# Hybrid block: top-k sparse attention plus decayed linear branch, gated merge

A Trainium2 kernel in raw Bass, and a series of changes to it. Each change is traced through the code, then its result is given.

The kernel normalises x on DVE and transposes it on PE, then walks 43 projection units, each cut into four quarters called places, with side jobs (index scores, top-k rounds, attention, decay branch) assigned to places by `plan` and `round_plan`. Weights arrive by DMA into raw slots, Act rounds each slot into a high part (`hi_made`), and Pool or DVE subtracts to form the low part (`lo_by_pool`, `lo_by_dve`), so that PE can multiply split operands. Projections accumulate in the two `pj` banks, while side jobs take turns on the `tr`, `qb` and `ob` banks. Eight gate and branch chunks and nine output units follow. Every engine runs its own unrolled program, and counting semaphores order engines against each other and, where an engine's queue order is not enough, against its own earlier instructions.

## The inputs

The reference program's inputs, by name, type and shape:

~~~text
x: float32 [1, 512, 1024]
norm_g: float32 [1, 1024]
w_in: float32 [1, 1024, 7768]
conv_w: float32 [1, 4, 1024]
conv_b: float32 [1, 1024]
b_igate: float32 [1, 4]
b_fgate: float32 [1, 4]
head_norm_g: float32 [1, 512]
w_branch_a: float32 [1, 512, 1024]
w_branch_b: float32 [1, 512, 1024]
w_out: float32 [1, 1024, 1024]
final_norm_g: float32 [1024]
~~~

## The kernel

This version passes the check below. Parts that the changes do not touch are left out, as marked.

~~~python
from contextlib import ExitStack
import concourse.bass as bass
from concourse import mybir
ALU = mybir.AluOpType
ACT = mybir.ActivationFunctionType
F32 = mybir.dt.float32
F32R = mybir.dt.float32r
P = 128
D_MODEL = 1024
SEQ = 512
CHUNK = 64
EPS = 1e-6
A_HEADS, A_DIM = 8, 64
IDX_HEADS, IDX_DIM = 16, 64
B_HEADS, B_DIM = 4, 128
CONV_WIDTH = 4
TOPK = min(256, SEQ // 4)
ROPE_THETA = 500000.0
ROT = A_DIM // 4
HALF = ROT // 2
WIDTH = 512
TILES = SEQ // P
KT = D_MODEL // P
KW = WIDTH // P
SIZES = (("aq", 512), ("ak", 512), ("av", 512), ("az", 512), ("iq", 1024), ("ik", 64), ("iw", 16),
         ("bq", 512), ("bk", 512), ("bv", 512), ("bz", 512), ("bo", 512), ("bi", 4), ("bf", 4),
         ("ga", 1024), ("gb", 1024))
COL = {}
N_IN = 0
# ... lines 30 to 32 left out
SMALL_A = IDX_DIM + IDX_HEADS
SMALL = SMALL_A + 2 * B_HEADS
GROUPS = ("iq0", "iq1", "aq", "ak", "bq", "bk", "bv", "av", "bo", "bz", "az")
GROUP_COL = {"iq0": COL["iq"], "iq1": COL["iq"] + WIDTH, **{n: COL[n] for n in GROUPS[2:]}}
CHAN_GROUPS = ("bq", "bk")
UNITS = [("small", 0)] + [(g, j) for g in GROUPS for j in ((3, 2, 1) if g in ("iq0", "iq1") else range(TILES))]
UNIT = {u: n for n, u in enumerate(UNITS)}
N_IQ = 6
STAGED = [u for u in UNITS if u[0] in ("iq0", "iq1", "aq", "ak")]
SLOT = 1024
N_SMALL_SLOTS = 1
GATE0 = N_SMALL_SLOTS + 4 * len(GROUPS)
OUT0 = GATE0 + 3 * KT
N_SLOTS = OUT0 + KT
DVE_SLOTS = (0, OUT0 + 2, OUT0 + 4, OUT0 + 6, OUT0 + 7)
RAW = 3
LAST_PLACE = OUT0 + KT - 2
LATE0 = OUT0 + KT - 3
SPLIT = 7
RELUS = 4
def group_slot(g):
    return N_SMALL_SLOTS + 4 * GROUPS.index(g)
SCORES = [(i, h) for i in (3, 2, 1) for h in range(IDX_HEADS)]
ATTN = [(i, h) for i in range(TILES) for h in range(A_HEADS)]
def first_quarter(g):
    return 4 * [u[0] for u in UNITS].index(g)
def score_place(s):
    return first_quarter("iq1") + 4 + (4 * s) // 5
def attn_place(s):
    return first_quarter("bo") + 7 + s
SPLIT_AT = {attn_place(A_HEADS * i - 6) if i else attn_place(-3): i for i in range(TILES)}
def plan():
    at = {}
    def put(p, *job):
        at.setdefault(p, []).append(job)
    first = {g: first_quarter(g) for g in GROUPS}
    put(first["iq0"], "small_tok")
    put(first["iq0"] + 3, "ik_chan")
    put(first["iq0"] + 8, "gate_rows", 1)
    put(first["iq0"] + 8, "gate_rows", 0)
    put(first["iq1"] + 3, "gate_cols")
    for n, u in enumerate(STAGED):
        put(4 * UNIT[u] + 4 + 2, "stage_chan", n)
    for s in range(len(SCORES)):
        put(score_place(s), "score", s)
    for h in range(B_HEADS):
        p = first["av"] + 4 * h
        put(p, "decay_rows", h)
        put(p, "qk_b", h, 0)
        put(p + 1, "qk_b", h, 1)
        put(p + 2, "qk_b", h, 2)
        put(p + 3, "qk_b", h, 3)
        for i in range(TILES):
            put(p + 4 + i, "pv_b", h, i)
    for p in range(len(ATTN) + 4):
        q = attn_place(p)
        if p >= 4:
            put(q, "pv_a", p - 4)
        if 2 <= p < len(ATTN) + 2:
            put(q, "probs_chan", p - 2)
        if p < len(ATTN):
            put(q, "qk_a", p)
    for j in range(TILES):
        put(first["bz"] + 4 * j + 7, "out_b_chan", j)
        if j < TILES - 1:
            put(first["az"] + 4 * j + 6, "out_a_chan", j)
    return at, first
SIDE, FIRST = plan()
OUT_UNITS = [(i, s, slice(s * WIDTH, (s + 1) * WIDTH)) for i in range(TILES) for s in range(2)][:-1] + \
    [(TILES - 1, 1, slice(WIDTH, WIDTH + WIDTH // 2)), (TILES - 1, 2, slice(WIDTH + WIDTH // 2, 2 * WIDTH))]
LAST_SIDE = ("out_a_chan", TILES - 1)
RING_OF = {"small_tok": "tr", "ik_chan": "tr", "gate_rows": "tr", "gate_cols": "tr", "stage_chan": "tr",
           "decay_rows": "tr", "probs_chan": "tr", "out_a_chan": "tr", "out_b_chan": "tr",
           "score": "q", "qk_b": "q", "qk_a": "q", "pv_b": "o", "pv_a": "o"}
def fills():
# ... lines 108 to 122 left out
BANK, BEFORE, ORDER = fills()
OUT_ORDER = sorted([("out_a_chan", j) for j in range(TILES)] + [("out_b_chan", j) for j in range(TILES)],
                   key=ORDER.get)
ROUNDS = TOPK // 8
def round_plan():
    at = {}
    start = score_place(IDX_HEADS - 1) + 1
    place = start
    for r in range(ROUNDS):
        at.setdefault(place, []).append((3, r))
        place += 4 if first_quarter("ak") <= place < first_quarter("bq") else 2
    pairs = place
    assert pairs > score_place(len(SCORES) - 1)
    for r in range(ROUNDS):
        at.setdefault(pairs + 3 * r, []).append((2, r))
        at.setdefault(pairs + 3 * r, []).append((1, r))
    return at
TOPK_AT = round_plan()
NO_KEY = -3.0e38
TAKEN = -3.3e38
BETWEEN = -3.15e38
MASKED = -1.0e30
def hybrid_kernel(nc, x, norm_g, w_in, conv_w, conv_b, b_igate, b_fgate, head_norm_g,
                  w_branch_a, w_branch_b, w_out, final_norm_g, ident_d, rope_d, out):
    ctx = ExitStack()
    with ctx:
        def sem(name):
            return ctx.enter_context(nc.semaphore(name))
        top = [(nc.sbuf_base + 31) // 32 * 32]
        def zone(size):
            at = top[0]
            top[0] += size
            return at
        def at(name, shape, dt, offset):
            return nc.alloc_sbuf_tensor_at(name, shape, dt, offset=offset)
# ... lines 158 to 177 left out
        def const(name, shape, dt=F32):
            size = 4
            for n in shape[1:]:
                size *= n
            t = at(name, shape, dt, o[0])
            o[0] += (size + 31) // 32 * 32
            assert o[0] <= z_const + 4096
            return t
# ... lines 186 to 218 left out
        PACKED = P * TILES * (TILES + 1) // 2
# ... lines 220 to 244 left out
        U_LEN = SEQ + CONV_WIDTH
# ... lines 246 to 270 left out
        pj = [ctx.enter_context(nc.psum_tensor(f"pj{b}", [P, WIDTH], F32)) for b in range(2)]
        tr = [ctx.enter_context(nc.psum_tensor(f"tr{b}", [P, WIDTH], F32)) for b in range(2)]
        qb = [ctx.enter_context(nc.psum_tensor(f"qb{b}", [P, WIDTH], F32)) for b in range(2)]
        ob = [ctx.enter_context(nc.psum_tensor(f"ob{b}", [P, WIDTH], F32)) for b in range(2)]
        start_banks = [pj[0], pj[1], tr[0], tr[1], qb[0], qb[1], ob[0], ob[1]]
        BANKS = {"tr": tr, "q": qb, "o": ob}
        x_in = [sem(f"x_in{j}") for j in range(TILES)]
        const_in = sem("const_in")
        late_in = sem("late_in")
        norm_row_in = sem("norm_row_in")
        final_row_in = sem("final_row_in")
        x_again_in = sem("x_again_in")
        raw_in = [sem(f"raw_in{r}") for r in range(RAW + N_SLOTS - LATE0)]
# ... lines 284 to 307 left out
        en_made = sem("en_made")
        rotated = sem("rotated")
        part_hi_made = sem("part_hi_made")
        part_lo_made = sem("part_lo_made")
        q_a_turned = sem("q_a_turned")
        q_hi_made = sem("q_hi_made")
        q_lo_made = sem("q_lo_made")
        q_doubled = sem("q_doubled")
        relu_made = sem("relu_made")
        relu_used = sem("relu_used")
        conv_done = sem("conv_done")
        qk_b_ready = sem("qk_b_ready")
        decay_made = sem("decay_made")
        decay_cut = sem("decay_cut")
# ... lines 322 to 327 left out
        probs_made = sem("probs_made")
        probs_t_made = sem("probs_t_made")
        o_a_made = sem("o_a_made")
        b_var_made = sem("b_var_made")
        b_root = sem("b_root")
        zg_scaled = sem("zg_scaled")
        b_normed = sem("b_normed")
        gated_made = sem("gated_made")
        o_hi = sem("o_hi")
        o_lo = sem("o_lo")
        pad_made = sem("pad_made")
        eps_made = sem("eps_made")
        sig_made = sem("sig_made")
        sig_used = sem("sig_used")
        branch_full = sem("branch_full")
        branch_free = sem("branch_free")
        merged = sem("merged")
        m_hi_made = sem("m_hi_made")
        m_lo_made = sem("m_lo_made")
        y_added = sem("y_added")
        y_squared = sem("y_squared")
        y_ms = sem("y_ms")
# ... lines 350 to 359 left out
        def slot_pos(n):
            if n < GATE0:
                return n % SPLIT
            if n < OUT0:
                return (GATE0 + 3 * ((n - GATE0) // 3 % 2) + (n - GATE0) % 3) % SPLIT
            if n == LAST_PLACE:
                return SPLIT
            return (n - OUT0 + GATE0 + 6 - (n > LAST_PLACE)) % SPLIT
        def split_slot(n):
            p = slot_pos(n)
            return (w_last[0][:, :], w_last[1][:, :]) if p == SPLIT else (w_hi[:, p, :], w_lo[:, p, :])
        def raw_place(n):
            return n % RAW if n < LATE0 else RAW + n - LATE0
        def raw_slot(n):
            return w_raw[:, n % RAW, :] if n < LATE0 else w_late[n - LATE0][:, :]
        def slot_before(n):
            for m in range(n - 1, -1, -1):
                if slot_pos(m) == slot_pos(n):
                    return m
            return None
        def out_bank(m):
            return (len(UNITS) + 2 * KT + m) % 2
        def wait_lo(eng, n):
            if n in DVE_SLOTS:
                eng.wait_ge(lo_by_dve, DVE_SLOTS.index(n) + 1)
            else:
                eng.wait_ge(lo_by_pool, sum(1 for m in range(n + 1) if m not in DVE_SLOTS))
        def remainder(eng, n):
            eng.wait_ge(hi_made, n + 1)
            m = slot_size(n)
            hi, lo = split_slot(n)
            eng.tensor_tensor(lo[:, 0:m], raw_slot(n)[:, 0:m], hi[:, 0:m].bitcast(F32), ALU.subtract).then_inc(lo_by_dve if n in DVE_SLOTS else lo_by_pool, 1)
        def slot_size(n):
            return KT * SMALL if n == 0 else SLOT
        def bank_of(job):
            return BANKS[RING_OF[job[0]]][BANK[job]]
        def wait_full(eng, job):
            eng.wait_ge(side_done, ORDER[job] + 1)
        def wait_read(eng, job):
            kind = job[0]
            if kind == "small_tok":
                eng.wait_ge(small_copied, 1)
            elif kind == "ik_chan":
                eng.wait_ge(ik_lo_made, 1)
            elif kind == "gate_rows":
                eng.wait_ge(rows_read, 2 - job[1])
            elif kind == "gate_cols":
                eng.wait_ge(gate_tok_made, 1)
            elif kind == "stage_chan":
                if STAGED[job[1]][0] == "aq":
                    eng.wait_ge(q_a_turned, job[1] - N_IQ + 1)
                else:
                    eng.wait_ge(part_lo_made, 2 * part_unit(job) + 2)
            elif kind == "score":
                eng.wait_ge(relu_made, job[1] + 1)
            elif kind == "decay_rows":
                eng.wait_ge(decay_cut, (job[1] + 1) * TILES)
            elif kind == "qk_b":
                eng.wait_ge(sp_made, job[1] * TILES + job[2] + 1)
            elif kind == "pv_b":
                eng.wait_ge(cell_made, job[1] * TILES + job[2] + 1)
            elif kind == "qk_a":
                eng.wait_ge(z_made, job[1] + 1)
            elif kind == "probs_chan":
                eng.wait_ge(probs_t_made, job[1] + 1)
            elif kind == "pv_a":
                eng.wait_ge(o_a_made, ATTN[job[1]][0] + 1)
            else:
                eng.wait_ge(o_lo, OUT_ORDER.index(job) + 1)
        def wait_unit_read(eng, u):
            if u >= len(UNITS) + 2 * KT:
                eng.wait_ge(y_added, u - len(UNITS) - 2 * KT + 1)
            elif u >= len(UNITS):
                eng.wait_ge(sig_made, u - len(UNITS) + 1)
            elif UNITS[u][0] == "bo":
                eng.wait_ge(gate_t_made, UNITS[u][1] + 1)
            elif UNITS[u][0] in ("bz", "az"):
                eng.wait_ge(zt_made, u - UNIT[("bz", 0)] + 1)
            else:
                eng.wait_ge(unit_out, u + 1)
        def wait_slot_used(eng, n):
            if n < N_SMALL_SLOTS:
                eng.wait_ge(unit_full, 1)
            elif n < GATE0:
                g, q = divmod(n - N_SMALL_SLOTS, 4)
                if q < 3:
                    eng.wait_ge(slot_used, 3 * g + q + 1)
                else:
                    eng.wait_ge(unit_full, max(u for u, v in enumerate(UNITS) if v[0] == GROUPS[g]) + 1)
            elif n < OUT0:
                c, q = divmod(n - GATE0, 3)
                if q < 2:
                    eng.wait_ge(unit_full, len(UNITS) + 2 * c + q + 1)
                else:
                    eng.wait_ge(branch_full, 2 * c + 2)
# ... lines 455 to 464 left out
        def part_unit(job):
            return job[1] if job[1] < N_IQ else job[1] - TILES
        def unit_slots(u):
            g, j = UNITS[u]
            if g == "small":
                return []
            n = group_slot(g) + 4
            if g in ("iq0", "iq1"):
                return {3: [n, n + 1], 2: [n + 2], 1: [n + 3]}[j]
            if g == "az":
                return [n + j] if j < 3 else []
            return [n + j]
        def slots_quarter(u):
            if u == UNIT[("iq0", 3)]:
                return 0
            return 1 if u + 1 < len(UNITS) and UNITS[u + 1][0] != UNITS[u][0] else -1
        @block.sync
        def _(sp):
# ... lines 483 to 516 left out
            for n in range(LATE0):
# ... lines 518 to 528 left out
                if n == group_slot("bo"):
                    sp.wait_ge(relu_used, len(SCORES))
                    sp.dma_start(norm_b_row[:, :], head_norm_g.partition_broadcast(P)).then_inc(norm_row_in, 16)
            wait_slot_used(sp, OUT0 - 2)
            sp.dma_start(x_again[:, :, :], x_t).then_inc(x_again_in, 16)
            sp.wait_ge(branch_full, 2 * KT)
# ... lines 535 to 541 left out
        def raw_count(n):
            def dmas(m):
                return 2 if m == 0 or (GATE0 <= m < OUT0 and (m - GATE0) % 3 == 2) else 1
            return 16 * sum(dmas(m) for m in range(n + 1) if raw_place(m) == raw_place(n))
        @block.gpsimd
        def _(pool):
            pool.memset(one_col[:, :], 1.0)
            pool.memset(eps_col[:, 0:1], EPS)
            pool.memset(eps_col[:, 1:2], 4 * EPS).then_inc(eps_made, 1)
            pool.memset(mask0, 0.0).then_inc(pool_step, 1)
            pool.wait_ge(pool_step, 1)
            pool.memset(mask0[0:CHUNK, CHUNK:P], MASKED)
            pool.memset(conv_in[:, :, 0:CONV_WIDTH], 0.0).then_inc(pad_made, 1)
            def side(p):
                for job in SIDE.get(p, []):
                    if job[0] == "qk_b":
                        h, j = job[1:]
                        e = h * TILES + j
                        pool.wait_ge(decay_made, e + 1)
                        d = decay[:, e % 2, 0:P]
                        pool.affine_select(out=d, in_=d, compare_op=ALU.is_ge, fill=0.0, base=0,
                                           pattern=[[1, P]], channel_multiplier=-1).then_inc(decay_cut, 1)
            for n in range(N_SMALL_SLOTS, N_SMALL_SLOTS + 4):
                remainder(pool, n)
            for u, (g, j) in enumerate(UNITS):
                if slots_quarter(u) < 0:
                    for n in unit_slots(u):
                        remainder(pool, n)
                for q in range(4):
                    side(4 * u + q)
                    if q == slots_quarter(u):
                        for n in unit_slots(u):
                            remainder(pool, n)
                if (g, j) == ("bq", 0):
                    wait_full(pool, ("score", len(SCORES) - 1))
                    pool.memset(v_b[:, :, :, B_DIM:B_DIM + 1], 1.0).then_inc(v_ones_made, 1)
                if g == "bz":
                    if j == 0:
                        pool.wait_ge(norm_row_in, 16)
                    pool.wait_ge(zt_made, j + 1)
                    pool.tensor_tensor(gated[:, j % 2, :], gated[:, j % 2, :], norm_b_row[:, :], ALU.mult)\
                        .then_inc(zg_scaled, 1)
            for c in range(KT):
                for n in range(GATE0 + 3 * (c + 1), GATE0 + 3 * (c + 2)):
                    if n not in DVE_SLOTS:
                        remainder(pool, n)
                if c == KT - 1:
                    for n in range(OUT0 + 3, N_SLOTS):
                        if n not in DVE_SLOTS:
                            remainder(pool, n)
                pool.wait_ge(m_hi_made, c + 1)
                pool.tensor_tensor(m_lo[:, c, :], prod[:, c % 2, 0, :], m_hi[:, c, :].bitcast(F32), ALU.subtract)\
                    .then_inc(m_lo_made, 1)
        @block.scalar
        def _(act):
            steps = [0]
            def link(ins):
                steps[0] += 1
                ins.then_inc(act_step, 1)
                act.wait_ge(act_step, steps[0])
            act.dma_start(ident[:, :], ident_d).then_inc(const_in, 16)
            act.dma_start(norm_col[:, :], norm_g).then_inc(const_in, 16)
            act.wait_ge(eps_made, 1)
            link(act.activation(rstd[:, 0:1], eps_col[:, 0:1], ACT.Sqrt))
            for j in range(TILES):
# ... lines 607 to 610 left out
                act.activation(rstd[:, j:j + 1], sumsq[:, j:j + 1], ACT.Sqrt, bias=eps_col[:, 0:1],
                               scale=1.0 / D_MODEL).then_inc(x_root, 1)
            def round_slot(n):
                act.wait_ge(raw_in[raw_place(n)], raw_count(n))
                if n == LAST_PLACE:
                    act.wait_ge(branch_full, 2 * KT - 1)
                elif slot_before(n) is not None:
                    wait_slot_used(act, slot_before(n))
                m = slot_size(n)
                act.activation(split_slot(n)[0][:, 0:m], raw_slot(n)[:, 0:m], ACT.Copy).then_inc(hi_made, 1)
            round_slot(0)
            act.wait_ge(const_in, 32)
            for k in range(KT):
                act.wait_ge(x_turned, k + 1)
                act.activation(h_hi[:, k, :], start_banks[k][:, :], ACT.Copy, scale=norm_col[:, k:k + 1])\
                    .then_inc(h_hi_made, 1)
                if k in (1, 4, 7):
                    round_slot(1 + k // 3)
            round_slot(4)
            def job_side(job):
                kind = job[0]
                if kind == "ik_chan":
                    wait_full(act, job)
                    act.activation(ik_hi[:, :], bank_of(job)[:, :], ACT.Copy).then_inc(ik_hi_made, 1)
                elif kind == "small_tok":
                    act.wait_ge(gate_in, 1)
# ... lines 637 to 648 left out
                elif kind == "stage_chan":
# ... lines 650 to 652 left out
                    for e in range(2):
                        src, hi, _ = part(job, e)
                        act.activation(hi, src, ACT.Copy).then_inc(part_hi_made, 1)
                elif kind == "score":
                    s = job[1]
# ... lines 658 to 662 left out
                    act.activation(relu[:, s % RELUS, 0:w], bank_of(job)[:, 0:w], ACT.Relu,
                                   scale=float(IDX_DIM) ** -0.5).then_inc(relu_made, 1)
                elif kind == "qk_b":
                    h, j = job[1:]
# ... lines 667 to 693 left out
            def evacuate(u):
# ... lines 695 to 698 left out
                if g == "small":
                    act.activation(small_chan[:, :], src[0:SMALL, :], ACT.Copy).then_inc(done, 1)
                elif g in ("iq0", "iq1", "aq", "ak"):
                    n = STAGED.index((g, j))
                    if n >= 2:
                        old = ("stage_chan", n - 2)
                        wait_full(act, old)
                    act.activation(stage[:, n % 2, :], src[:, :], ACT.Copy).then_inc(done, 1)
                elif g in CHAN_GROUPS:
                    b = j + (0 if g == "bq" else B_HEADS)
                    if b == 0:
                        wait_full(act, ("stage_chan", len(STAGED) - 1))
                        act.wait_ge(late_in, 16 * 5)
                    if b >= 2:
# ... lines 713 to 722 left out
                elif g == "av":
                    act.activation(v_a[:, j, :], src[:, :], ACT.Copy).then_inc(done, 1)
                else:
                    n = 4 * ("bo", "bz", "az").index(g) + j
                    if 2 <= n < 2 + TILES:
                        act.wait_ge(bo_scaled, n - 1)
                    elif n >= 2 + TILES:
                        act.wait_ge(zt_made, n - 1 - TILES)
                    act.activation(gate_ring[n % 2][:, :], src[:, :], ACT.Tanh, scale=0.5).then_inc(gate_t_made, 1)
            def split_queries(i):
                if i == 0:
                    wait_full(act, ("pv_b", B_HEADS - 1, TILES - 1))
                if i >= 2:
                    wait_full(act, ("qk_a", A_HEADS * (i - 1) - 1))
                act.wait_ge(q_a_turned, i + 1)
                for e in range(2):
                    same = slice(e * A_DIM, (e + 1) * A_DIM)
                    act.activation(q_twice[same, i % 2, e, :, :], q_a[same, :, i * P:(i + 1) * P], ACT.Copy)\
                        .then_inc(q_hi_made, 1)
                for e in range(2):
                    same, other = slice(e * A_DIM, (e + 1) * A_DIM), slice((1 - e) * A_DIM, (2 - e) * A_DIM)
                    act.activation(q_twice[other, i % 2, e, :, :], q_a[same, :, i * P:(i + 1) * P], ACT.Copy)\
                        .then_inc(q_doubled, 1)
            def silu_conv(b):
                act.wait_ge(conv_done, b + 1)
                act.activation(qk_b[:, b, :], conv_acc[:, b % 2, :], ACT.Silu).then_inc(qk_b_ready, 1)
            for u, (g, j) in enumerate(UNITS):
                if slots_quarter(u) < 0:
                    for n in unit_slots(u):
                        round_slot(n)
                for q in range(4):
                    if q == 3:
                        evacuate(u)
                    if 4 * u + q in SPLIT_AT:
                        split_queries(SPLIT_AT[4 * u + q])
                    for job in SIDE.get(4 * u + q, []):
                        job_side(job)
                    if q == slots_quarter(u):
                        for n in unit_slots(u):
                            round_slot(n)
                    if q == 3 and UNITS[u - 1][0] in CHAN_GROUPS:
                        b = UNITS[u - 1][1] + (0 if UNITS[u - 1][0] == "bq" else B_HEADS)
                        silu_conv(b)
                if (g, j) == ("bz", 0):
                    act.wait_ge(b_var_made, TILES)
                    act.activation(b_rstd[:, :, :], mean_var[:, :, :, 1], ACT.Sqrt, bias=eps_col[:, 1:2])\
                        .then_inc(b_root, 1)
            for c in range(KT):
                for n in range(GATE0 + 3 * (c + 1), GATE0 + 3 * (c + 2)):
                    round_slot(n)
                for s in range(2):
# ... lines 774 to 779 left out
                    if c == 0 and s == 0:
                        act.wait_ge(gated_made, 2 * TILES)
                    act.activation(sig[:, c % 2, s, :], pj[u % 2][:, :], ACT.Sigmoid).then_inc(sig_made, 1)
                    if c == 0 and s == 0:
# ... lines 784 to 787 left out
                act.wait_ge(merged, c + 1)
                act.activation(m_hi[:, c, :], prod[:, c % 2, 0, :], ACT.Copy).then_inc(m_hi_made, 1)
            for m, (i, piece, cols) in enumerate(OUT_UNITS):
                width = cols.stop - cols.start
# ... lines 792 to 796 left out
                if cols.stop == D_MODEL:
                    act.wait_ge(y_squared, m + 1)
                    act.wait_ge(y_ms, i + 1)
                    act.activation(out_rstd[:, i:i + 1], out_sq[:, i, piece:piece + 1], ACT.Sqrt,
                                   bias=out_ms[:, i:i + 1], scale=1.0 / D_MODEL).then_inc(y_root, 1)
                    act.wait_ge(y_rstd, i + 1)
                    act.wait_ge(y_gained, m + 1)
                    half = y_norm[:, i % 2, WIDTH:D_MODEL]
                    act.activation(half, half, ACT.Copy, scale=out_rstd[:, i:i + 1]).then_inc(y_scaled_act, 1)
                    act.wait_ge(y_scaled_act, i + 1)
                    act.dma_start(out.rearrange("(t p) d -> p t d", p=P)[:, i, WIDTH:D_MODEL], half)\
                        .then_inc(stored[i % 2], 16)
        @block.vector
        def _(dve):
            steps = [0]
            def link(ins):
                steps[0] += 1
                ins.then_inc(dve_step, 1)
                dve.wait_ge(dve_step, steps[0])
            for j in range(TILES):
                dve.wait_ge(x_root, j + 1)
                link(dve.reciprocal(rstd[:, j:j + 1], rstd[:, j:j + 1]))
                dve.tensor_scalar(x_norm[:, j, :], x_tok[:, j, :], rstd[:, j:j + 1], None, ALU.mult)\
                    .then_inc(x_scaled, 1)
            remainder(dve, 0)
            dve.wait_ge(const_in, 32)
            for k in range(KT):
                dve.wait_ge(h_hi_made, k + 1)
                dve.scalar_tensor_tensor(out=h_lo[:, k, :], in0=start_banks[k][:, :], scalar=norm_col[:, k:k + 1],
                                         in1=h_hi[:, k, :].bitcast(F32), op0=ALU.mult, op1=ALU.subtract)\
                    .then_inc(h_lo_made, 1)
            dve.wait_ge(late_in, 16 * 5)
            def rotate(dst, src, tmp, cos, sin):
                link(dve.tensor_tensor(tmp[..., 0:HALF], src[..., HALF:ROT], sin[..., 0:HALF], ALU.mult))
                link(dve.tensor_tensor(tmp[..., HALF:ROT], src[..., 0:HALF], sin[..., HALF:ROT], ALU.mult))
                link(dve.tensor_tensor(dst[..., 0:ROT], src[..., 0:ROT], cos, ALU.mult))
                return dve.tensor_tensor(dst[..., 0:ROT], dst[..., 0:ROT], tmp, ALU.add)
            def absolute(dst, src):
                return dve.scalar_tensor_tensor(out=dst, in0=src, scalar=-1.0, in1=src, op0=ALU.mult, op1=ALU.max)
# ... lines 836 to 852 left out
            def forget_log():
                dve.wait_ge(gate_ln, 1)
                dve.tensor_tensor(gate_l[:, :, B_HEADS:], gate_l[:, :, B_HEADS:], gate_t[:, :, :], ALU.subtract)\
                    .then_inc(gate_logs, 1)
# ... lines 857 to 892 left out
            def top_round(i, r):
                w = (i + 1) * P
                acc = score[:, i - 1, 0:w]
                link(dve.max(top8[:, i, :], acc))
                link(dve.match_replace(acc, top8[:, i, :], acc, TAKEN))
                if r == ROUNDS - 1:
                    link(dve.tensor_scalar(acc, acc, BETWEEN, MASKED, ALU.is_gt, ALU.mult))
# ... lines 900 to 910 left out
            def packed(j):
                return P * (TILES * j - j * (j - 1) // 2)
            def job_side(job):
# ... lines 914 to 933 left out
                elif kind == "qk_b":
# ... lines 935 to 941 left out
                    dve.scalar_tensor_tensor(out=sp[:, h % 2, packed(j):packed(j) + w], in0=bank_of(job)[:, 0:w],
                                             scalar=float(B_DIM) ** -0.5, in1=decay[:, e % 2, 0:w],
                                             op0=ALU.mult, op1=ALU.mult).then_inc(sp_made, 1)
                elif kind == "qk_a":
                    s = job[1]
# ... lines 947 to 979 left out
                    dve.scalar_tensor_tensor(
                        out=lo[:, :, j * P:(j + 1) * P], in0=bank_of(job)[:, :].rearrange("p (b t) -> p b t", t=P),
                        scalar=0.5, in1=hi[:, :, j * P:(j + 1) * P].bitcast(F32), op0=ALU.mult, op1=ALU.subtract)\
                        .then_inc(o_lo, 1)
            def split_queries(i):
                for e in range(2):
                    same = slice(e * A_DIM, (e + 1) * A_DIM)
                    dve.wait_ge(q_hi_made, 2 * i + e + 1)
                    hi = q_twice[same, i % 2, e, :, :]
                    dve.tensor_tensor(q_lo[same, i % 2, :, :], q_a[same, :, i * P:(i + 1) * P], hi.bitcast(F32),
                                      ALU.subtract).then_inc(q_lo_made, 1)
            def cell_scale():
                wait_read(dve, ("pv_b", B_HEADS - 1, TILES - 1))
                dve.wait_ge(en_made, 1)
                link(absolute(den[:, :, :], cell[:, :, :, B_DIM]))
                link(dve.tensor_tensor(den[:, :, :], den[:, :, :], en_m[:, :, :], ALU.max))
                link(dve.reciprocal(den[:, :, :], den[:, :, :]))
            def unit(u):
                g, j = UNITS[u]
                if g in ("iq0", "iq1", "aq", "ak"):
                    n = STAGED.index((g, j))
                    wait_unit_read(dve, u)
                    st = stage[:, n % 2, :].rearrange("p (h d) -> p h d", d=A_DIM)
                    cos = rope[:, j, 0, :].unsqueeze(1).to_broadcast([P, A_HEADS, ROT])
                    sin = rope[:, j, 1, :].unsqueeze(1).to_broadcast([P, A_HEADS, ROT])
                    rotate(st, st, rot_t[:, n % 2, :, :], cos, sin).then_inc(rotated, 1)
                    if n == 0:
                        forget_log()
                elif g in CHAN_GROUPS:
                    conv(j + (0 if g == "bq" else B_HEADS))
                elif g == "bo":
                    if j == 0:
                        cell_scale()
                    dve.wait_ge(gate_t_made, j + 1)
                    c = cell[:, j, :, 0:B_DIM]
                    link(dve.tensor_tensor(c, c, den[:, j, :].unsqueeze(2).to_broadcast([P, B_HEADS, B_DIM]), ALU.mult))
                    ins = dve.scalar_tensor_tensor(out=c, in0=gate_ring[j % 2][:, :].rearrange("p (h d) -> p h d", d=B_DIM),
                                                   scalar=1.0, in1=c, op0=ALU.add, op1=ALU.mult)
                    ins.then_inc(bo_scaled, 1)
                elif g in ("bz", "az"):
                    n = 4 * ("bo", "bz", "az").index(g) + j
                    m = n - 4
                    dve.wait_ge(gate_t_made, n + 1)
                    if m >= 2:
                        wait_full(dve, OUT_ORDER[m - 2])
                    ring = gated[:, m % 2, :]
                    ins = dve.scalar_tensor_tensor(out=ring, in0=gate_ring[n % 2][:, :], scalar=1.0,
                                                   in1=pj[u % 2][:, :], op0=ALU.add, op1=ALU.mult)
                    ins.then_inc(zt_made, 1)
                    if g == "bz":
                        if j == 0:
                            dve.wait_ge(b_root, 1)
                            link(dve.reciprocal(b_rstd[:, :, :], b_rstd[:, :, :]))
                        for h in range(B_HEADS):
                            c = cell[:, j, h, 0:B_DIM]
                            ins = dve.tensor_scalar(c, c, mean_var[:, j, h, 0:1], b_rstd[:, j, h:h + 1],
                                                    ALU.subtract, ALU.mult)
                        ins.then_inc(b_normed, 1)
            def unit_rest(u):
                g, j = UNITS[u]
                if g == "bo":
                    dve.wait_ge(bo_scaled, j + 1)
                    for h in range(B_HEADS):
                        ins = dve.bn_stats(bn6[:, h, :], cell[:, j, h, 0:B_DIM])
                    link(ins)
                    for h in range(B_HEADS):
                        ins = dve.bn_aggr(mean_var[:, j, h, :], bn6[:, h, :])
                    ins.then_inc(b_var_made, 1)
                    dve.wait_ge(b_var_made, j + 1)
                elif g == "bz":
                    ring = gated[:, j % 2, :].rearrange("p (h d) -> p h d", d=B_DIM)
                    dve.wait_ge(zg_scaled, j + 1)
                    dve.wait_ge(b_normed, j + 1)
                    dve.tensor_tensor(ring, ring, cell[:, j, :, 0:B_DIM], ALU.mult).then_inc(gated_made, 1)
                elif g == "az":
                    ring = gated[:, (TILES + j) % 2, :]
                    dve.wait_ge(zt_made, TILES + j + 1)
                    dve.tensor_tensor(ring, ring, o_a[:, j, :], ALU.mult).then_inc(gated_made, 1)
            for u in range(len(UNITS)):
                for q in range(4):
                    p = 4 * u + q
                    if p in SPLIT_AT:
                        split_queries(SPLIT_AT[p])
                    for job in SIDE.get(p, []):
                        job_side(job)
                    for i, r in TOPK_AT.get(p, []):
                        top_round(i, r)
                    if q == 0 and u > 0:
                        unit_rest(u - 1)
                unit(u)
            unit_rest(len(UNITS) - 1)
            for c in range(KT):
                if c == 0:
                    job_side(LAST_SIDE)
                if c == KT - 1:
                    for n in DVE_SLOTS[1:3]:
                        remainder(dve, n)
                for s in range(2):
                    n = 2 * c + s
                    u = len(UNITS) + n
                    wait_unit_read(dve, u)
                    dve.wait_ge(branch_full, n + 1)
                    if c >= 2:
                        dve.wait_ge(m_lo_made, c - 1)
                    if c == KT - 1 and s == 1:
                        remainder(dve, OUT0 + 6)
                    bank = (qb if s == 0 else ob)[c % 2]
                    dve.tensor_tensor(prod[:, c % 2, s, :], bank[:, :], sig[:, c % 2, s, :], ALU.mult)\
                        .then_inc(sig_used, 1)
                dve.wait_ge(sig_used, 2 * c + 2)
                dve.tensor_tensor(prod[:, c % 2, 0, :], prod[:, c % 2, 0, :], prod[:, c % 2, 1, :], ALU.add)\
                    .then_inc(merged, 1)
# ... lines 1092 to 1094 left out
            for m, (i, piece, cols) in enumerate(OUT_UNITS):
                width = cols.stop - cols.start
                if cols.stop == D_MODEL:
# ... lines 1098 to 1100 left out
                    dve.tensor_scalar(out_ms[:, i:i + 1], out_sq[:, i, 0:1], 1.0 / D_MODEL, EPS, ALU.mult, ALU.add)\
                        .then_inc(y_ms, 1)
                dve.wait_ge(unit_full, len(UNITS) + 2 * KT + m + 1)
                if piece == 0 and i >= 2:
                    dve.wait_ge(y_scaled, i - 1)
# ... lines 1106 to 1112 left out
                if cols.stop == D_MODEL:
# ... lines 1114 to 1117 left out
                    dve.tensor_scalar(y_norm[:, i % 2, 0:WIDTH], y_norm[:, i % 2, 0:WIDTH], out_rstd[:, i:i + 1], None,
                                      ALU.mult).then_inc(y_scaled, 1)
        @block.tensor
        def _(pe):
            def three(bank, a, b, first, last):
                (a_hi, a_lo), (b_hi, b_lo) = a, b
                pe.matmul(bank, a_hi, b_hi, start=first, stop=False)
                pe.matmul(bank, a_hi, b_lo, start=False, stop=False)
                return pe.matmul(bank, a_lo, b_hi, start=False, stop=last)
            def w_part(n, a, b):
                hi, lo = split_slot(n)
                return hi[:, a:b], lo[:, a:b]
            def h_part(k, a, b):
                return h_hi[:, k, a:b], h_lo[:, k, a:b]
            pe.wait_ge(const_in, 32)
            for j in range(TILES):
                pe.wait_ge(x_scaled, j + 1)
                for k in range(KT):
                    ins = pe.transpose(start_banks[k][:, j * P:(j + 1) * P], x_norm[:, j, k * P:(k + 1) * P], ident[:, :])
                    if j == TILES - 1:
                        ins.then_inc(x_turned, 1)
            def side(job):
                kind = job[0]
                bank = bank_of(job)
                if BEFORE[job] is not None:
                    wait_read(pe, BEFORE[job])
# ... lines 1144 to 1169 left out
                elif kind == "score":
# ... lines 1171 to 1175 left out
                    if s in (0, 8, 24, 40):
                        wait_read(pe, ("stage_chan", STAGED.index(("iq0" if h < 8 else "iq1", i))))
                    queries = iq_parts[:, h % 2, h // 2, (i - 1) * P:i * P]
                    pe.matmul(bank[:, 0:w], queries, ik_hi[:, 0:w], start=True, stop=False)
# ... lines 1180 to 1200 left out
                elif kind == "qk_a":
                    s = job[1]
                    i, h = ATTN[s]
                    w = (i + 1) * P
                    if s == 0:
                        wait_read(pe, ("stage_chan", len(STAGED) - 1))
                    if h == 0:
                        pe.wait_ge(q_doubled, 2 * (i + 1))
                        pe.wait_ge(q_lo_made, 2 * (i + 1))
                    e, b = h % 2, h // 2
                    r = slice(e * A_DIM, (e + 1) * A_DIM)
                    pe.matmul(bank[:, 0:w], q_twice[:, i % 2, e, b, :], k_parts[:, e, b, 0:w], start=True, stop=False)
                    ins = pe.matmul(bank[:, 0:w], q_lo[r, i % 2, b, :], k_parts[r, e, b, 0:w], start=False, stop=True)
                elif kind == "probs_chan":
                    s = job[1]
# ... lines 1216 to 1225 left out
                elif kind in ("out_a_chan", "out_b_chan"):
                    pe.wait_ge(gated_made, OUT_ORDER.index(job) + 1)
                    ring = gated[:, OUT_ORDER.index(job) % 2, :]
                    for b in range(KW):
                        ins = pe.transpose(bank[:, b * P:(b + 1) * P], ring[:, b * P:(b + 1) * P], ident[:, :])
                ins.then_inc(side_done, 1)
            for u, (g, j) in enumerate(UNITS):
                bank = pj[u % 2]
                if u >= 2:
                    wait_unit_read(pe, u - 2)
                if g == "small":
                    wait_lo(pe, 0)
                    for k in range(KT):
                        pe.wait_ge(h_lo_made, k + 1)
                        ins = three(bank[0:SMALL, :], w_part(0, k * SMALL, (k + 1) * SMALL), h_part(k, 0, SEQ),
                                    k == 0, k == KT - 1)
                    ins.then_inc(unit_full, 1)
                    continue
                units = [v for v in UNITS if v[0] == g]
                for q in range(4):
# ... lines 1246 to 1284 left out
            for m, (i, piece, cols) in enumerate(OUT_UNITS):
                wait_unit_read(pe, len(UNITS) + 2 * KT + m - 2)
                t = slice(i * P, (i + 1) * P)
                bank = pj[out_bank(m)][:, 0:cols.stop - cols.start]
# ... lines 1289 to 1295 left out
_INS = ["x", "norm_g", "w_in", "conv_w", "conv_b", "b_igate", "b_fgate", "head_norm_g",
        "w_branch_a", "w_branch_b", "w_out", "final_norm_g"]
def _rope_table():
    import numpy as np
    inv = np.float32(ROPE_THETA) ** (-(np.arange(HALF, dtype=np.float32) * np.float32(2.0) / np.float32(ROT)))
    ang = np.arange(SEQ, dtype=np.float32)[:, None] * inv.astype(np.float32)[None, :]
    cos, sin = np.cos(ang), np.sin(ang)
    return np.stack([np.concatenate([cos, cos], 1), np.concatenate([-sin, sin], 1)], 1).astype(np.float32)
def kernel(**inputs):
# ... lines 1305 to 1309 left out
    def give(name, a):
        arrays[name] = a
        args.append(nc.dram_tensor(name, a.shape, mybir.dt.from_np(a.dtype), kind="ExternalInput").ap())
# ... lines 1313 to 1323 left out
    args.append(nc.dram_tensor("out_0", (SEQ, D_MODEL), F32, kind="ExternalOutput").ap())
# ... lines 1325 to 1328 left out
~~~

## The check

Each version is built for the chip and then run in the instruction-level simulator with its race detector on. The run must end, and the outputs must be finite and agree with the reference within bounds. A version can fail by a data race (a PSUM bank conflict among them), a semaphore race, a deadlock, NaN or inf, wrong values, a read of memory that it has not written, or a refusal by the build. The simulator fills memory that was never written with NaN and refuses most reads of bytes that still belong to an earlier tile.

## Change 1, to the kernel above

This one passes the check and is taken as given; a later change starts from it.

~~~diff
--- before.py
+++ after.py
@@ -1016,6 +1016,14 @@
                     ins = dve.scalar_tensor_tensor(out=c, in0=gate_ring[j % 2][:, :].rearrange("p (h d) -> p h d", d=B_DIM),
                                                    scalar=1.0, in1=c, op0=ALU.add, op1=ALU.mult)
                     ins.then_inc(bo_scaled, 1)
+                    dve.wait_ge(bo_scaled, j + 1)
+                    for h in range(B_HEADS):
+                        ins = dve.bn_stats(bn6[:, h, :], cell[:, j, h, 0:B_DIM])
+                    link(ins)
+                    for h in range(B_HEADS):
+                        ins = dve.bn_aggr(mean_var[:, j, h, :], bn6[:, h, :])
+                    ins.then_inc(b_var_made, 1)
+                    dve.wait_ge(b_var_made, j + 1)
                 elif g in ("bz", "az"):
                     n = 4 * ("bo", "bz", "az").index(g) + j
                     m = n - 4
@@ -1026,7 +1034,10 @@
                     ins = dve.scalar_tensor_tensor(out=ring, in0=gate_ring[n % 2][:, :], scalar=1.0,
                                                    in1=pj[u % 2][:, :], op0=ALU.add, op1=ALU.mult)
                     ins.then_inc(zt_made, 1)
-                    if g == "bz":
+                    dve.wait_ge(zt_made, m + 1)
+                    if g == "az":
+                        dve.tensor_tensor(ring, ring, o_a[:, j, :], ALU.mult).then_inc(gated_made, 1)
+                    else:
                         if j == 0:
                             dve.wait_ge(b_root, 1)
                             link(dve.reciprocal(b_rstd[:, :, :], b_rstd[:, :, :]))
@@ -1034,27 +1045,11 @@
                             c = cell[:, j, h, 0:B_DIM]
                             ins = dve.tensor_scalar(c, c, mean_var[:, j, h, 0:1], b_rstd[:, j, h:h + 1],
                                                     ALU.subtract, ALU.mult)
-                        ins.then_inc(b_normed, 1)
-            def unit_rest(u):
-                g, j = UNITS[u]
-                if g == "bo":
-                    dve.wait_ge(bo_scaled, j + 1)
-                    for h in range(B_HEADS):
-                        ins = dve.bn_stats(bn6[:, h, :], cell[:, j, h, 0:B_DIM])
-                    link(ins)
-                    for h in range(B_HEADS):
-                        ins = dve.bn_aggr(mean_var[:, j, h, :], bn6[:, h, :])
-                    ins.then_inc(b_var_made, 1)
-                    dve.wait_ge(b_var_made, j + 1)
-                elif g == "bz":
-                    ring = gated[:, j % 2, :].rearrange("p (h d) -> p h d", d=B_DIM)
-                    dve.wait_ge(zg_scaled, j + 1)
-                    dve.wait_ge(b_normed, j + 1)
-                    dve.tensor_tensor(ring, ring, cell[:, j, :, 0:B_DIM], ALU.mult).then_inc(gated_made, 1)
-                elif g == "az":
-                    ring = gated[:, (TILES + j) % 2, :]
-                    dve.wait_ge(zt_made, TILES + j + 1)
-                    dve.tensor_tensor(ring, ring, o_a[:, j, :], ALU.mult).then_inc(gated_made, 1)
+                        link(ins)
+                        dve.wait_ge(zg_scaled, j + 1)
+                        dve.tensor_tensor(ring.rearrange("p (h d) -> p h d", d=B_DIM),
+                                          ring.rearrange("p (h d) -> p h d", d=B_DIM), cell[:, j, :, 0:B_DIM],
+                                          ALU.mult).then_inc(gated_made, 1)
             for u in range(len(UNITS)):
                 for q in range(4):
                     p = 4 * u + q
@@ -1064,10 +1059,7 @@
                         job_side(job)
                     for i, r in TOPK_AT.get(p, []):
                         top_round(i, r)
-                    if q == 0 and u > 0:
-                        unit_rest(u - 1)
                 unit(u)
-            unit_rest(len(UNITS) - 1)
             for c in range(KT):
                 if c == 0:
                     job_side(LAST_SIDE)
~~~

## Change 2, on top of change 1

This one passes the check and is taken as given; some later changes start from it.

~~~diff
--- before.py
+++ after.py
@@ -331,7 +331,6 @@
         b_var_made = sem("b_var_made")
         b_root = sem("b_root")
         zg_scaled = sem("zg_scaled")
-        b_normed = sem("b_normed")
         gated_made = sem("gated_made")
         o_hi = sem("o_hi")
         o_lo = sem("o_lo")
@@ -340,7 +339,6 @@
         sig_made = sem("sig_made")
         sig_used = sem("sig_used")
         branch_full = sem("branch_full")
-        branch_free = sem("branch_free")
         merged = sem("merged")
         m_hi_made = sem("m_hi_made")
         m_lo_made = sem("m_lo_made")
~~~

## Change 3, on top of change 2

~~~diff
--- before.py
+++ after.py
@@ -339,6 +339,7 @@
         sig_made = sem("sig_made")
         sig_used = sem("sig_used")
         branch_full = sem("branch_full")
+        branch_free = sem("branch_free")
         merged = sem("merged")
         m_hi_made = sem("m_hi_made")
         m_lo_made = sem("m_lo_made")
@@ -559,6 +560,12 @@
                         d = decay[:, e % 2, 0:P]
                         pool.affine_select(out=d, in_=d, compare_op=ALU.is_ge, fill=0.0, base=0,
                                            pattern=[[1, P]], channel_multiplier=-1).then_inc(decay_cut, 1)
+            def twice(i):
+                for e in range(2):
+                    same, other = slice(e * A_DIM, (e + 1) * A_DIM), slice((1 - e) * A_DIM, (2 - e) * A_DIM)
+                    pool.wait_ge(q_hi_made, 2 * i + e + 1)
+                    pool.tensor_copy(q_twice[other, i % 2, e, :, :], q_twice[same, i % 2, e, :, :])\
+                        .then_inc(q_doubled, 1)
             for n in range(N_SMALL_SLOTS, N_SMALL_SLOTS + 4):
                 remainder(pool, n)
             for u, (g, j) in enumerate(UNITS):
@@ -567,6 +574,8 @@
                         remainder(pool, n)
                 for q in range(4):
                     side(4 * u + q)
+                    if 4 * u + q in SPLIT_AT:
+                        twice(SPLIT_AT[4 * u + q])
                     if q == slots_quarter(u):
                         for n in unit_slots(u):
                             remainder(pool, n)
~~~

The change declares branch_free again and adds a Pool function twice, which at each SPLIT_AT place copies q_twice from the same to the other partitions and increments q_doubled. Two things are to be checked: whether each q_twice[other] block has one writer, or ordered writers, before qk_a reads it, and whether q_doubled reaching 2 * (i + 1) means all copies for tile i have landed.

`q_twice[other, i % 2, e]` is written by the second loop of Act's `split_queries`, from `q_a`, and now also by Pool's `twice`, behind `q_hi_made`. No wait orders either writer after the other.

Both writers increment `q_doubled`, four times a tile, while PE waits `2 * (i + 1)`. Act's two satisfy tile 0 with Pool's copies still in flight.

An earlier break lies on Pool itself. `SPLIT_AT` gives tile 0 place 128, quarter 0 of unit 32, and Pool has just issued `remainder(pool, 38)`, which writes all 128 partitions of its low slot. The Trainium skill (GPSIMD Engine Reference) says each Q7 core starts the next instruction once its own share is done, and nothing but an instruction's own implementation synchronises the cores. The first copy moves partitions 0-63 to 64-127, so core 0, which serves its first 16 partitions, writes 64-79 while core 4 may still be writing the same partitions, at other bytes, for slot 38. Pool waits only for `q_hi_made` 1, never for `lo_by_pool`. That needs only the first of Act's high copies, ahead of Act's own writes to `other`, so this unordered pair is met first.

Verdict: it fails with a data race.

Result: the version failed with a data race.

~~~text
RaceCondition: Serialization hazard (Pool instruction with Q7 core 4 writing SBUF partitions 64-79 then Pool instruction with Q7 core 0 writing SBUF partitions 64-79): the earlier instruction is Pool instruction #66 and engine Pool is only synchronized with Pool instructions through #64 when the current instruction issues; two Q7 cores both reading, or both writing, the same 16 SBUF partitions at the same time can corrupt data and hang the Pool engine (seen on trn2 hardware). Make the Pool engine wait for the earlier instruction's completion before it issues the current one.
Earlier instruction:
[cut]
~~~

## Change 4, to the kernel above

~~~diff
--- before.py
+++ after.py
@@ -340,7 +340,6 @@
         sig_made = sem("sig_made")
         sig_used = sem("sig_used")
         branch_full = sem("branch_full")
-        branch_free = sem("branch_free")
         merged = sem("merged")
         m_hi_made = sem("m_hi_made")
         m_lo_made = sem("m_lo_made")
@@ -1016,6 +1015,14 @@
                     ins = dve.scalar_tensor_tensor(out=c, in0=gate_ring[j % 2][:, :].rearrange("p (h d) -> p h d", d=B_DIM),
                                                    scalar=1.0, in1=c, op0=ALU.add, op1=ALU.mult)
                     ins.then_inc(bo_scaled, 1)
+                    dve.wait_ge(bo_scaled, j + 1)
+                    for h in range(B_HEADS):
+                        ins = dve.bn_stats(bn6[:, h, :], cell[:, j, h, 0:B_DIM])
+                    link(ins)
+                    for h in range(B_HEADS):
+                        ins = dve.bn_aggr(mean_var[:, j, h, :], bn6[:, h, :])
+                    ins.then_inc(b_var_made, 1)
+                    dve.wait_ge(b_var_made, j + 1)
                 elif g in ("bz", "az"):
                     n = 4 * ("bo", "bz", "az").index(g) + j
                     m = n - 4
@@ -1077,12 +1084,12 @@
                 for s in range(2):
                     n = 2 * c + s
                     u = len(UNITS) + n
+                    if c == KT - 1 and s == 1:
+                        remainder(dve, OUT0 + 6)
                     wait_unit_read(dve, u)
                     dve.wait_ge(branch_full, n + 1)
                     if c >= 2:
                         dve.wait_ge(m_lo_made, c - 1)
-                    if c == KT - 1 and s == 1:
-                        remainder(dve, OUT0 + 6)
                     bank = (qb if s == 0 else ob)[c % 2]
                     dve.tensor_tensor(prod[:, c % 2, s, :], bank[:, :], sig[:, c % 2, s, :], ALU.mult)\
                         .then_inc(sig_used, 1)
~~~

The change adds the bn_stats and bn_aggr sequence to unit's bo branch, keeps unit_rest, drops branch_free, and moves remainder(dve, OUT0 + 6) before that pass's waits. Two things are to be checked: whether b_var_made reaching TILES means mean_var is final for every tile when Act reads it, and whether remainder writes w_last[1] only after PE's last read of any bytes beneath it.

The bo branch of `unit` now runs `bn_stats`, `link`, `bn_aggr` and a `b_var_made` increment, and `unit_rest` runs them again for the same j. The count rises by two a tile. Act's `act.wait_ge(b_var_made, TILES)` wants 4, which tile 1's second pass supplies, so it no longer covers tiles 2 and 3.

`remainder(dve, OUT0 + 6)` waits `hi_made` 76, behind Act's `branch_full` 15, which DVE awaited at s == 0. The bytes beneath `w_last[1]` are not printed; the break comes long before.

Tile 0 leaves `b_var_made` at 2. In unit(32), j = 1, the aggregates bring 3, but `dve.wait_ge(b_var_made, j + 1)` asks for 2 and passes at once. At place 132, `unit_rest(32)` waits `bo_scaled` 2, already met, and its `bn_stats` for head 0 overwrites `bn6[:, 0, :]`, which unit(32)'s `bn_aggr` for head 0 reads. The preceding `link` reached only the four `bn_stats`; no printed wait before that overwrite asks for 3. `cell` is unchanged, so a chip would rewrite equal statistics, yet the write is unordered. Act's wait, after bz 0, comes later.

Verdict: it fails with a data race.

Result: the version failed with a data race.

~~~text
RaceCondition: Single-core race (core 0)
WRITE(bn6_76) without proper synchronization with prior op READ(bn6_76) which is DVE instruction #337, but this WRITE is only synchronized with DVE instructions through #336.
Prior Instruction I-2149 : DVE BNStatsAggregate wait:S[dve_step]>=183 out=[dt.float32@mean_var_77_set+8:[[32, 128], [1, 2]]] in=[dt.float32@bn6_76_set:[[24, 128], [1, 6]]] 
Current Instruction I-2157 : DVE BNStats wait:S[bo_scaled]>=2 out=[dt.float32@bn6_76_set:[[24, 128], [1, 6]]] in=[dt.float32@cell_127_set+516:[[2064, 128], [1, 128]]] 
~~~

## Change 5, on top of change 2

~~~diff
--- before.py
+++ after.py
@@ -59,8 +59,8 @@
 def score_place(s):
     return first_quarter("iq1") + 4 + (4 * s) // 5
 def attn_place(s):
-    return first_quarter("bo") + 7 + s
-SPLIT_AT = {attn_place(A_HEADS * i - 6) if i else attn_place(-3): i for i in range(TILES)}
+    return first_quarter("bo") + 6 + s
+SPLIT_AT = {attn_place(A_HEADS * i - 6) if i else attn_place(-2): i for i in range(TILES)}
 def plan():
     at = {}
     def put(p, *job):
@@ -127,11 +127,9 @@
 def round_plan():
     at = {}
     start = score_place(IDX_HEADS - 1) + 1
-    place = start
     for r in range(ROUNDS):
-        at.setdefault(place, []).append((3, r))
-        place += 4 if first_quarter("ak") <= place < first_quarter("bq") else 2
-    pairs = place
+        at.setdefault(start + 2 * r, []).append((3, r))
+    pairs = start + 2 * ROUNDS
     assert pairs > score_place(len(SCORES) - 1)
     for r in range(ROUNDS):
         at.setdefault(pairs + 3 * r, []).append((2, r))
@@ -311,8 +309,7 @@
         part_lo_made = sem("part_lo_made")
         q_a_turned = sem("q_a_turned")
         q_hi_made = sem("q_hi_made")
-        q_lo_made = sem("q_lo_made")
-        q_doubled = sem("q_doubled")
+        q_split = sem("q_split")
         relu_made = sem("relu_made")
         relu_used = sem("relu_used")
         conv_done = sem("conv_done")
@@ -562,14 +559,10 @@
             for n in range(N_SMALL_SLOTS, N_SMALL_SLOTS + 4):
                 remainder(pool, n)
             for u, (g, j) in enumerate(UNITS):
-                if slots_quarter(u) < 0:
-                    for n in unit_slots(u):
-                        remainder(pool, n)
+                for n in unit_slots(u):
+                    remainder(pool, n)
                 for q in range(4):
                     side(4 * u + q)
-                    if q == slots_quarter(u):
-                        for n in unit_slots(u):
-                            remainder(pool, n)
                 if (g, j) == ("bq", 0):
                     wait_full(pool, ("score", len(SCORES) - 1))
                     pool.memset(v_b[:, :, :, B_DIM:B_DIM + 1], 1.0).then_inc(v_ones_made, 1)
@@ -737,15 +730,13 @@
                     same = slice(e * A_DIM, (e + 1) * A_DIM)
                     act.activation(q_twice[same, i % 2, e, :, :], q_a[same, :, i * P:(i + 1) * P], ACT.Copy)\
                         .then_inc(q_hi_made, 1)
-                for e in range(2):
-                    same, other = slice(e * A_DIM, (e + 1) * A_DIM), slice((1 - e) * A_DIM, (2 - e) * A_DIM)
-                    act.activation(q_twice[other, i % 2, e, :, :], q_a[same, :, i * P:(i + 1) * P], ACT.Copy)\
-                        .then_inc(q_doubled, 1)
             def silu_conv(b):
                 act.wait_ge(conv_done, b + 1)
                 act.activation(qk_b[:, b, :], conv_acc[:, b % 2, :], ACT.Silu).then_inc(qk_b_ready, 1)
             for u, (g, j) in enumerate(UNITS):
-                if slots_quarter(u) < 0:
+                first_job = u == UNIT[("iq0", 3)]
+                slots_at = 0 if first_job else 1 if u + 1 < len(UNITS) and UNITS[u + 1][0] != g else -1
+                if slots_at < 0:
                     for n in unit_slots(u):
                         round_slot(n)
                 for q in range(4):
@@ -755,7 +746,7 @@
                         split_queries(SPLIT_AT[4 * u + q])
                     for job in SIDE.get(4 * u + q, []):
                         job_side(job)
-                    if q == slots_quarter(u):
+                    if q == slots_at:
                         for n in unit_slots(u):
                             round_slot(n)
                     if q == 3 and UNITS[u - 1][0] in CHAN_GROUPS:
@@ -981,11 +972,12 @@
                         .then_inc(o_lo, 1)
             def split_queries(i):
                 for e in range(2):
-                    same = slice(e * A_DIM, (e + 1) * A_DIM)
+                    same, other = slice(e * A_DIM, (e + 1) * A_DIM), slice((1 - e) * A_DIM, (2 - e) * A_DIM)
                     dve.wait_ge(q_hi_made, 2 * i + e + 1)
                     hi = q_twice[same, i % 2, e, :, :]
                     dve.tensor_tensor(q_lo[same, i % 2, :, :], q_a[same, :, i * P:(i + 1) * P], hi.bitcast(F32),
-                                      ALU.subtract).then_inc(q_lo_made, 1)
+                                      ALU.subtract).then_inc(q_split, 1)
+                    dve.tensor_copy(q_twice[other, i % 2, e, :, :], hi).then_inc(q_split, 1)
             def cell_scale():
                 wait_read(dve, ("pv_b", B_HEADS - 1, TILES - 1))
                 dve.wait_ge(en_made, 1)
@@ -1195,8 +1187,7 @@
                     if s == 0:
                         wait_read(pe, ("stage_chan", len(STAGED) - 1))
                     if h == 0:
-                        pe.wait_ge(q_doubled, 2 * (i + 1))
-                        pe.wait_ge(q_lo_made, 2 * (i + 1))
+                        pe.wait_ge(q_split, 4 * (i + 1))
                     e, b = h % 2, h // 2
                     r = slice(e * A_DIM, (e + 1) * A_DIM)
                     pe.matmul(bank[:, 0:w], q_twice[:, i % 2, e, b, :], k_parts[:, e, b, 0:w], start=True, stop=False)
~~~

The change moves the second q_twice copy from Act to DVE under one semaphore q_split, runs Pool's remainders before each unit's side jobs, and shifts attention and top-k places. Two things are to be checked: whether Pool's hi_made waits can be met without the decay_cut increments now behind them, and whether q_split reaching 4 * (i + 1) means q_lo and both q_twice copies are complete for qk_a.

Pool's `side` acts only on qk_b jobs, places 108 to 123, units 27 to 30. In units 27 to 29 its remainders already stood first. In unit 30 the remainder of slot 36, `hi_made` 37, now precedes `decay_cut` 13 to 16. Act issues `round_slot(36)` after places 120 and 121, jobs e = 12 and 13. `decay` holds two buffers, `e % 2`, so those need e = 10 and 11 read, hence at most `decay_cut` 12, which Pool issued in unit 29. The slot's reuse needs `slot_used` 22, PE's quarter 0, whose qk_b and decay_rows banks are freed by earlier jobs, again at most `decay_cut` 12. No circle forms.

DVE issues four `q_split` increments a tile behind `q_hi_made`; on its in-order queue number 4(i + 1) is tile i's last. Act awaits qk_a 7 or 15 before reusing `i % 2`, and DVE follows Act. Splits at 128, 132, 140, 148 precede tile starts 130, 138, 146, 154. Top-k starts at 33 and 65, after scores at 32 and 57, and ends at 110.

Verdict: it passes the check.

Result: the version passed the check.
